# Moving the post-attention residual's transpose and high/low split from PE and PSUM to VectorE block transposes in SBUF

A Trainium2 kernel in raw Bass, reviewed for correctness before it was run.

## The reference

~~~python
import math
import jax, jax.numpy as jnp
from jax import lax
import numpy as np
D_MODEL = 2048
BATCH = 1
SEQ = 256
DEPTH = 2
N_MIXERS = 2
ATTN_HEADS = 8
ATTN_HEAD_DIM = 128
ATTN_V_DIM = 2 * ATTN_HEAD_DIM
ATTN_QK_WIDTH = ATTN_HEADS * 2 * ATTN_HEAD_DIM
ATTN_WIDTH = ATTN_HEADS * ATTN_V_DIM
CONV_WIDTH = D_MODEL
CONV_KERNEL = 31
REL_BUCKETS = 32
REL_MAX_DIST = 128
Q_BLOCK = 128
EPS = 1e-6
LN_EPS = 1e-5
N_ATTN_LAYERS = (DEPTH + 1) // 2
N_CONV_LAYERS = DEPTH // 2
kernel_name = "hybrid_diffattn_conformer_encoder"
def _rmsnorm(x, gain):
    x32 = x.astype(jnp.float32)
    y = x32 * lax.rsqrt(jnp.mean(x32 * x32, axis=-1, keepdims=True) + EPS)
    return (y * gain.astype(jnp.float32)).astype(x.dtype)
def _rel_bucket(rel):
    nb = REL_BUCKETS // 2
    max_exact = nb // 2
    ret = jnp.where(rel > 0, nb, 0)
    n = jnp.abs(rel)
    nf = jnp.maximum(n, 1).astype(jnp.float32)
    large = max_exact + (jnp.log(nf / max_exact) / math.log(REL_MAX_DIST / max_exact)
                         * (nb - max_exact)).astype(jnp.int32)
    large = jnp.minimum(large, nb - 1)
    return ret + jnp.where(n < max_exact, n, large)
def _lambda_init(layer_idx):
    return 0.8 - 0.6 * math.exp(-0.3 * layer_idx)
def _diff_attention(xn, w_in, w_out, lq1, lk1, lq2, lk2, head_gain, rel_bias, lambda_init):
    B, S, _ = xn.shape
    h = xn @ w_in
    q, k, v, gate = jnp.split(h, [ATTN_QK_WIDTH, 2 * ATTN_QK_WIDTH,
                                  2 * ATTN_QK_WIDTH + ATTN_WIDTH], axis=-1)
    q = q.reshape(B, S, ATTN_HEADS, 2, ATTN_HEAD_DIM) * (ATTN_HEAD_DIM ** -0.5)
    k = k.reshape(B, S, ATTN_HEADS, 2, ATTN_HEAD_DIM)
    v = v.reshape(B, S, ATTN_HEADS, ATTN_V_DIM)
    f32 = jnp.float32
    lam = (jnp.exp(jnp.sum(lq1.astype(f32) * lk1.astype(f32)))
           - jnp.exp(jnp.sum(lq2.astype(f32) * lk2.astype(f32))) + lambda_init)
    k_pos = jnp.arange(S, dtype=jnp.int32)
    def block(n):
        start = n * Q_BLOCK
        qb = lax.dynamic_slice_in_dim(q, start, Q_BLOCK, axis=1)
        q_pos = start + jnp.arange(Q_BLOCK, dtype=jnp.int32)
        bias = rel_bias[_rel_bucket(k_pos[None, :] - q_pos[:, None])]
        bias = jnp.transpose(bias, (2, 0, 1)).astype(f32)
        s = jnp.einsum("bqhcd,bkhcd->bhcqk", qb, k).astype(f32) + bias[None, :, None]
        p = jax.nn.softmax(s, axis=-1)
        a = p[:, :, 0] - lam * p[:, :, 1]
        return jnp.einsum("bhqk,bkhe->bqhe", a.astype(v.dtype), v)
    o = lax.map(block, jnp.arange(S // Q_BLOCK))
    o = jnp.moveaxis(o, 0, 1).reshape(B, S, ATTN_HEADS, ATTN_V_DIM)
    o32 = o.astype(f32)
    o32 = (o32 * lax.rsqrt(jnp.mean(o32 * o32, axis=-1, keepdims=True) + EPS)
           * head_gain.astype(f32) * (1.0 - lambda_init))
    o = o32.astype(xn.dtype).reshape(B, S, ATTN_WIDTH)
    return (o * jax.nn.silu(gate)) @ w_out
def _conformer_conv(xn, w_in, b_in, dw, dw_b, ln_g, ln_b, w_out, b_out):
    h = xn @ w_in + b_in
    a, g, z = jnp.split(h, [CONV_WIDTH, 2 * CONV_WIDTH], axis=-1)
    u = a * jax.nn.sigmoid(g)
    u = lax.conv_general_dilated(
        u, dw.reshape(CONV_KERNEL, 1, CONV_WIDTH).astype(u.dtype),
        window_strides=(1,), padding=((CONV_KERNEL // 2, CONV_KERNEL // 2),),
        dimension_numbers=("NWC", "WIO", "NWC"),
        feature_group_count=CONV_WIDTH) + dw_b
    u32 = u.astype(jnp.float32)
    mu = jnp.mean(u32, axis=-1, keepdims=True)
    var = jnp.mean(jnp.square(u32 - mu), axis=-1, keepdims=True)
    u32 = (u32 - mu) * lax.rsqrt(var + LN_EPS) * ln_g.astype(jnp.float32) + ln_b.astype(jnp.float32)
    u = jax.nn.silu(u32).astype(xn.dtype)
    return (u * jax.nn.silu(z)) @ w_out + b_out
def setup_inputs(seed: int = 0) -> dict:
    key = jax.random.key(seed)
    ks = jax.random.split(key, 20)
    nrm = jax.random.normal
    D, NA, NC = D_MODEL, N_ATTN_LAYERS, N_CONV_LAYERS
    attn_in_w = 2 * ATTN_QK_WIDTH + 2 * ATTN_WIDTH
    return {
        "x": nrm(ks[0], (BATCH, SEQ, D), jnp.float32),
        "norm_gain": 1.0 + 0.05 * nrm(ks[1], (DEPTH, D), jnp.float32),
        "final_gain": 1.0 + 0.05 * nrm(ks[2], (D,), jnp.float32),
        "rel_bias": 0.5 * nrm(ks[3], (REL_BUCKETS, ATTN_HEADS), jnp.float32),
        "attn_w_in": nrm(ks[4], (NA, D, attn_in_w), jnp.float32) * D ** -0.5,
        "attn_w_out": nrm(ks[5], (NA, ATTN_WIDTH, D), jnp.float32) * ATTN_WIDTH ** -0.5,
        "attn_lq1": 0.1 * nrm(ks[6], (NA, ATTN_HEAD_DIM), jnp.float32),
        "attn_lk1": 0.1 * nrm(ks[7], (NA, ATTN_HEAD_DIM), jnp.float32),
        "attn_lq2": 0.1 * nrm(ks[8], (NA, ATTN_HEAD_DIM), jnp.float32),
        "attn_lk2": 0.1 * nrm(ks[9], (NA, ATTN_HEAD_DIM), jnp.float32),
        "attn_head_gain": 1.0 + 0.05 * nrm(ks[10], (NA, ATTN_HEADS, ATTN_V_DIM), jnp.float32),
        "conv_w_in": nrm(ks[11], (NC, D, 3 * CONV_WIDTH), jnp.float32) * D ** -0.5,
        "conv_b_in": 0.02 * nrm(ks[12], (NC, 3 * CONV_WIDTH), jnp.float32),
        "conv_dw": nrm(ks[13], (NC, CONV_KERNEL, CONV_WIDTH), jnp.float32) * CONV_KERNEL ** -0.5,
        "conv_dw_b": 0.02 * nrm(ks[14], (NC, CONV_WIDTH), jnp.float32),
        "conv_ln_g": 1.0 + 0.05 * nrm(ks[15], (NC, CONV_WIDTH), jnp.float32),
        "conv_ln_b": 0.02 * nrm(ks[16], (NC, CONV_WIDTH), jnp.float32),
        "conv_w_out": nrm(ks[17], (NC, CONV_WIDTH, D), jnp.float32) * CONV_WIDTH ** -0.5,
        "conv_b_out": 0.02 * nrm(ks[18], (NC, D), jnp.float32),
    }
def reference(x, norm_gain, final_gain, rel_bias, attn_w_in, attn_w_out, attn_lq1, attn_lk1,
              attn_lq2, attn_lk2, attn_head_gain, conv_w_in, conv_b_in, conv_dw, conv_dw_b,
              conv_ln_g, conv_ln_b, conv_w_out, conv_b_out):
    for i in range(DEPTH):
        xn = _rmsnorm(x, norm_gain[i])
        j = i // N_MIXERS
        if i % N_MIXERS == 0:
            y = _diff_attention(xn, attn_w_in[j], attn_w_out[j], attn_lq1[j], attn_lk1[j],
                                attn_lq2[j], attn_lk2[j], attn_head_gain[j], rel_bias,
                                _lambda_init(i))
        else:
            y = _conformer_conv(xn, conv_w_in[j], conv_b_in[j], conv_dw[j], conv_dw_b[j],
                                conv_ln_g[j], conv_ln_b[j], conv_w_out[j], conv_b_out[j])
        x = x + y
    return _rmsnorm(x, final_gain)
_drawn_inputs = setup_inputs
def setup_inputs(seed=0):
    import zlib
    import numpy as np
    out = dict(_drawn_inputs(seed))
    spreads = {}
    factors = {'attn_lk2': 2.845,
     'conv_b_in': 6.054,
     'conv_dw_b': 4.714,
     'conv_ln_g': 2.969,
     'conv_ln_b': 8.0,
     'conv_b_out': 3.316}
    for name, (base, spread) in spreads.items():
        noise = np.random.default_rng([zlib.crc32(name.encode()), seed]).standard_normal(out[name].shape)
        drawn = base * np.exp(spread * noise) if base else spread * noise
        out[name] = __import__('jax').numpy.asarray(drawn.astype(out[name].dtype))
    for name, factor in factors.items():
        out[name] = (out[name] * factor).astype(out[name].dtype)
    return out
~~~

## The kernel before

This version passed the check below.

Parts that the change does not touch are left out, as marked.

~~~python
import math
from contextlib import ExitStack
import numpy as np
import concourse.bass as bass
from concourse import mybir
from concourse.alu_op_type import AluOpType as ALU
F32 = mybir.dt.float32
F32R = mybir.dt.float32r
ACT = mybir.ActivationFunctionType
AX = mybir.AxisListType
P = 128
SEQ = 256
D = 2048
HEADS = 8
HD = 128
VD = 2 * HD
TAPS = 31
BUCKETS = 32
MAX_DIST = 128
EPS = 1e-6
LN_EPS = 1e-5
LAMBDA_INIT = 0.8 - 0.6 * math.exp(-0.3 * 0)
ST = SEQ // P
KT = D // P
GW = 512
BLOCKS = KT // 2
GC = GW // 2
CK = 4
NCH = KT // CK
RING = 4
PAIRS = D // GW
REL = 2 * SEQ
BW = SEQ + P
PADW = SEQ + TAPS - 1
HALO = TAPS // 2
CHUNKS_ATT = 4 * NCH * PAIRS
CHUNKS_OUT = CHUNKS_ATT + NCH * PAIRS
CHUNKS_CONV = CHUNKS_OUT + 3 * NCH * PAIRS
CHUNKS = CHUNKS_CONV + NCH * PAIRS
HALVED = 3
WARM_UP = 12
POOL_FROM = CHUNKS_OUT + 2 * RING
POOL_TO = CHUNKS_CONV + RING
# ... lines 44 to 54 left out
def build(nc, x, x_turned, vectors, taps, final_gain, rel_bias, attn_w_in, attn_w_out, conv_w_in,
          conv_w_out, conv_b_out, onehot, out):
    with ExitStack() as ctx:
        def sb(name, shape, dt=F32, scope=ctx):
            return scope.enter_context(nc.sbuf_tensor("sb_" + name, shape, dt))
        def psum(name, shape):
            return ctx.enter_context(nc.psum_tensor("ps_" + name, shape, F32))
        def sem(name):
            return ctx.enter_context(nc.semaphore(name))
# ... lines 64 to 75 left out
        G_IN, G_CONV, G_HEAD, DW_B, LN_G, LN_B, B_A, B_G, B_Z = range(9)
# ... lines 77 to 106 left out
                rstd_bc = m_rows[:, ST - 1, D - SEQ:D]
                rstd_diag = o_rows[:, 0, 0:SEQ]
                q_parts = [sb(f"q_{part}", [P, 4, SEQ], F32R, two) for part in ("hi", "lo")]
                k_parts = [sb(f"k_{part}", [P, 4, SEQ], F32R, two) for part in ("hi", "lo")]
                v_parts = [sb(f"v_{part}", [P, ST, GW], F32R, two) for part in ("hi", "lo")]
                g_rows = sb("g_rows", [P, ST, GW], F32, two)
                probs = sb("probs", [P, 4, 2, SEQ], F32, two)
                k_scaled = probs[:, 0:2].rearrange("p a c s -> p a (c s)")
                a_parts = [q[:].rearrange("p (h k) s -> p h k s", h=2) for q in q_parts]
                bias_w = sb("bias_w", [P, 2, BW], F32, two)
            with ExitStack() as two:
                conv_hi = sb("conv_hi", [P, KT, SEQ], F32R, two)
                conv_lo = sb("conv_lo", [P, KT, SEQ], F32R, two)
                zT = sb("zT", [P, KT, SEQ], F32, two)
                diag = sb("diag", [P, 2, SEQ], F32, two)
        with ExitStack() as one:
            uT = sb("uT", [P, KT, PADW], F32, one)
            a_rows = sb("a_rows", [P, 2, 2, SEQ], F32, one)
            rstd_conv = sb("rstd_conv", [P, SEQ], F32, one)
            passed = sb("passed", [P, 2, ST, SEQ], F32, one)
        with ExitStack() as one:
            b_out_bc = sb("b_out_bc", [P, D], F32, one)
            gain_bc = sb("gain_bc", [P, D], F32, one)
            junk = sb("junk", [P, ST, GW], F32, one)
        acc = psum("acc", [P, 4, GW])
        bank_a = [psum(f"a{i}", [P, GW]) for i in range(2)]
        bank_d = [psum(f"d{i}", [P, GW]) for i in range(2)]
        line_dram = nc.dram_tensor("line_scratch", (HEADS, REL), F32, kind="Internal").ap()
        windows_dram = nc.dram_tensor("window_scratch", (HEADS, P, BW), F32, kind="Internal").ap()
        landed = [sem(f"chunk_landed{i}") for i in range(RING)]
        hi_ready = sem("hi_ready")
        lo_ready = sem("lo_ready")
        lo_ready_pool = sem("lo_ready_pool")
        w_free = sem("w_free")
        acc_free = sem("acc_free")
        a_full, a_free = sem("a_full"), sem("a_free")
        d_full, d_free = sem("d_full"), sem("d_free")
        split_hi = sem("split_hi")
        consts_ready = sem("consts_ready")
        vecs_landed, taps_landed, table_landed = sem("vecs_landed"), sem("taps_landed"), sem("table_landed")
        head_landed = [sem(f"head_landed{i}") for i in range(HALVED)]
        head_hi, head_lo = sem("head_hi"), sem("head_lo")
        rows_landed = [sem(f"rows_landed{i}") for i in range(ST)]
        x_split = sem("x_split")
        x_landed = [sem(f"x_landed{i}") for i in range(PAIRS)]
        lam_prod_ready, lam_exp_ready = sem("lam_prod_ready"), sem("lam_exp_ready")
        line_stored = sem("line_stored")
        windows_stored = sem("windows_stored")
        bias_landed = sem("bias_landed")
        ss_ready, ms_ready, sd_ready, rstd_ready = (sem("ss_ready"), sem("ms_ready"), sem("sd_ready"),
                                                    sem("rstd_ready"))
        part_hi = sem("part_hi")
        q_hi_ready, q_lo_ready, k_hi_ready, k_lo_ready, k_ready = (
            sem("q_hi_ready"), sem("q_lo_ready"), sem("k_hi_ready"), sem("k_lo_ready"), sem("k_ready"))
        rstd_diag_ready = sem("rstd_diag_ready")
        max_ready, exp_done, a_ready = sem("max_ready"), sem("exp_done"), sem("a_ready")
        o_ss_ready, o_ms_ready, o_sd_ready = sem("o_ss_ready"), sem("o_ms_ready"), sem("o_sd_ready")
        m_ready = sem("m_ready")
        dve_done = sem("dve_done")
        halo_clear = sem("halo_clear")
# ... lines 167 to 184 left out
        w_out = attn_w_out[0].rearrange("(kt p) n -> p kt n", p=P)
        cw_in = conv_w_in[0].rearrange("(kt p) (three n) -> p kt three n", p=P, three=3)
        cw_out = conv_w_out[0].rearrange("(kt p) n -> p kt n", p=P)
        x_rows = x[0].rearrange("(st p) n -> p st n", p=P)
        out_rows = out[0].rearrange("(st p) n -> p st n", p=P)
        CONV_GROUPS = [("ag", n) for n in range(D // GC)] + [("z", n) for n in range(PAIRS)]
        N_CONV = len(CONV_GROUPS)
        Z_FROM = D // GC
        G_OUT = 4 * PAIRS
        G_CONV_IN = G_OUT + PAIRS
        A_START, A_PER_PAIR = 3, 4
        A_CONV = A_START + A_PER_PAIR * PAIRS
        SPLITS = KT // 2
        D_SCORES = 0
        D_M = D_SCORES + 4 * PAIRS
        D_X1 = D_M + SPLITS
        LATE = NCH * N_CONV
        CONV_START, CONV_END = 6, LATE - 7
        STEPS = [(pair, tap) for pair in range(KT // 2) for tap in range(1, TAPS)]
        steps_at, done_at = {}, {}
        at = 0
        for i in range(CONV_START, CONV_END + 1):
            upto = len(STEPS) * (i + 1 - CONV_START) // (CONV_END + 1 - CONV_START)
            steps_at[i] = STEPS[at:upto]
            at = upto
            for pair, tap in steps_at[i]:
                if tap == TAPS - 1:
                    done_at[pair] = i
        LAST = KT // 2 - 1
        v_at, turn_at = {}, {}
        for pair, i in done_at.items():
            v_at[i + (pair < LAST)] = pair
            turn_at[i + 2 * (pair < LAST)] = pair
        LN_SLOT = done_at[LAST] + 1
        ALL_SUMS = 4 * BLOCKS + 1
# ... lines 220 to 234 left out
        def _(sp):
            def load(slot, src, cols=slice(0, GW)):
                sp.dma_start(w_raw[slot][:, :, cols], src).then_inc(landed[slot], 16)
            for q in range(PAIRS):
                sp.dma_start(xT[:, q * CK:(q + 1) * CK], x_turned[:, q * CK:(q + 1) * CK]).then_inc(x_landed[q], 16)
# ... lines 240 to 248 left out
            def load_pair(j, first):
                for t in range(4):
                    for i in range(NCH):
# ... lines 252 to 255 left out
                        if first and t == 1 and i in (1, 2):
                            st = i - 1
                            sp.dma_start(xs[:, st], x_rows[:, st]).then_inc(rows_landed[st], 16)
                    if t == (2 if first else 0):
                        if first:
# ... lines 261 to 295 left out
            for st in range(ST):
                for n, ready, count in ((3, out_ready, 2 * st + 1), (1, out_ready_act, 2 * st + 1),
                                        (0, out_ready, 2 * st + 2)):
                    cols = slice(n * GW, (n + 1) * GW)
                    sp.wait_ge(ready, count)
                    sp.dma_start(out_rows[:, st, cols], xs[:, st, cols]).then_inc(out_stored, 16)
            sp.wait_ge(out_stored, 16 * ST * PAIRS)
        @block.gpsimd
        def _(pool):
            pool.memset(grants[:, 0:1], 0.0).then_inc(w_free, RING)
            pool.memset(grants[:, 1:2], 0.0).then_inc(acc_free, 4)
            pool.memset(grants[:, 2:3], 0.0).then_inc(a_free, 2)
            pool.memset(grants[:, 3:4], 0.0).then_inc(d_free, 2)
            pool.memset(grants[:, 4:5], 0.0).then_inc(m_ready, 4)
            pool.memset(ident[:], 0.0).then_inc(consts_ready, 1)
# ... lines 311 to 331 left out
        def _(act):
# ... lines 333 to 351 left out
            for q in range(PAIRS):
                act.wait_ge(x_landed[q], 16)
                for kt in range(q * CK, (q + 1) * CK):
                    act.activation(act_hi[:, kt], xT[:, kt], ACT.Copy, scale=vecs[:, G_IN, kt:kt + 1]
                                   ).then_inc(split_hi, 1)
                if q < HALVED:
                    act.wait_ge(head_landed[q], 16)
                    act.wait_ge(w_free, RING)
                    act.activation(w_hi[q][:, 0:CK // 2], w_raw[q][:, 0:CK // 2], ACT.Copy).then_inc(head_hi, 1)
                    act.wait_ge(landed[q], 16)
                    act.activation(w_hi[q][:, CK // 2:], w_raw[q][:, CK // 2:], ACT.Copy).then_inc(hi_ready, 1)
                else:
                    high_part(q, q, 1)
# ... lines 365 to 368 left out
            act.wait_ge(a_full, 2)
            act.activation(line[:], bank_a[1][0:HEADS, :], ACT.Copy).then_inc(a_free, 1)
            act.wait_ge(a_free, 2 + 2)
            act.dma_start(line_dram, line[:]).then_inc(line_stored, 16)
# ... lines 373 to 382 left out
            act.activation(sd, ms, ACT.Sqrt).then_inc(sd_ready, 1)
            def high_of_a(n, par, dst):
                act.wait_ge(a_full, n + 1)
                act.activation(dst, bank_a[par][:], ACT.Copy).then_inc(part_hi, 1)
            def empty_acc(G, par, dst, func, scale):
                act.wait_ge(w_free, RING + NCH * (G + 1))
                for st in range(ST):
                    act.activation(dst[:, st], acc[:, 2 * par + st], func, scale=scale[:, st:st + 1]
                                   ).then_inc(acc_free, 1)
            def high_of_q(j):
                act.wait_ge(w_free, RING + NCH * (4 * j + 1))
# ... lines 394 to 396 left out
            def pair_slot(j, i):
                G, A = 4 * j, A_START + A_PER_PAIR * j
# ... lines 399 to 419 left out
                if i == 8:
                    for f in range(2):
                        act.wait_ge(k_ready, 2 * j + f + 1)
                        act.activation(k_parts[0][:, 2 * f:2 * f + 2].rearrange("p a s -> p (a s)"), k_scaled[:, f],
                                       ACT.Copy).then_inc(k_hi_ready, 1)
                if i == 13:
                    for h in range(2):
# ... lines 427 to 447 left out
            act.wait_ge(a_full, 3)
            act.activation(rstd_bc, bank_a[0][:, 0:SEQ], ACT.Copy).then_inc(a_free, 1)
            act.wait_ge(a_free, 2 + 3)
            for i in range(NCH, 16):
                pair_slot(0, i)
            with act.Fori(1, PAIRS - 1) as j:
                for i in range(16):
                    pair_slot(j, i)
            for i in range(16):
                pair_slot(PAIRS - 1, i)
                if i >= 12 and i < 15:
                    m_fills(i - 12)
            def hi_of(c):
                if c < CHUNKS:
                    doubled = min(max(c // RING + 1 - CHUNKS_OUT // RING, 0), Z_FROM)
                    high_part(c, c % RING, c // RING + 1 + doubled)
            def x1_fills(n):
                for f in (2 * n, 2 * n + 1):
                    split_fill(D_X1 + f, f, conv_hi, G_CONV)
            for i in range(NCH * PAIRS):
                if i == 0:
                    m_fills(3)
                if i % NCH == NCH - 1:
                    n = i // NCH
                    act.wait_ge(acc_free, 4 + 2 * (G_OUT + n + 1))
                    for st in range(ST):
                        act.activation(zT[:, 8 * st + 2 * n:8 * st + 2 * n + 2].rearrange("p k s -> p (k s)"),
                                       xs[:, st, n * GW:(n + 1) * GW], ACT.Square,
                                       accum_out=ss[:, 4 * st + n:4 * st + n + 1]).then_inc(ss_ready, 1)
                if i % NCH == 1 and i > NCH:
                    x1_fills(i // NCH - 1)
                hi_of(CHUNKS_ATT + i + RING)
            x1_fills(PAIRS - 1)
            act.wait_ge(ms_ready, 2)
            act.activation(sd, ms, ACT.Sqrt).then_inc(sd_ready, 1)
            def sums(pair):
                act.wait_ge(v_turned, pair + 1)
                for st in range(ST):
                    act.activation(passed[:, 0, st], bank_a[1][:, st * SEQ:(st + 1) * SEQ], ACT.Copy,
                                   accum_out=ln_sums[:, 0, st, pair:pair + 1]).then_inc(v_summed, 1)
                if pair == 0:
                    act.wait_ge(v_summed, 2)
                    act.activation(neg_trial, ln_sums[:, 0, :, 0], ACT.Copy, scale=-1.0 / GC).then_inc(v_summed, 1)
                    act.wait_ge(v_summed, 3)
                for st in range(ST):
                    act.activation(passed[:, 1, st], bank_a[1][:, st * SEQ:(st + 1) * SEQ], ACT.Square,
                                   bias=neg_trial[:, st:st + 1],
                                   accum_out=ln_sums[:, 1, st, pair:pair + 1]).then_inc(v_summed, 1)
# ... lines 496 to 503 left out
            def block_hi(b):
                act.wait_ge(gated, b + 1)
                act.wait_ge(w_free, RING + CHUNKS_CONV - NCH + b // 2 + 1)
                act.activation(block_of(conv_hi, b), gated_bank(b), ACT.Copy).then_inc(s_hi, 1)
            def sigmoids(n):
                act.wait_ge(acc_free, scaled_by(n))
                for k in range(2 * n, 2 * n + 2):
                    row, a = uT[:, k, HALO:HALO + SEQ], a_rows[:, n % 2, k % 2]
                    act.activation(row, row, ACT.Sigmoid, bias=vecs[:, B_G, k:k + 1]).then_inc(gate_ready, 1)
                    act.activation(a, a, ACT.Identity, bias=vecs[:, B_A, k:k + 1]).then_inc(gate_ready, 1)
            def z_silus(n):
                act.wait_ge(acc_free, scaled_by(Z_FROM + n))
                for k in range(4 * n, 4 * n + 4):
                    act.activation(zT[:, k], zT[:, k], ACT.Silu, bias=vecs[:, B_Z, k:k + 1]).then_inc(z_done, 1)
            def first_tap(pair):
                if pair == 0:
                    act.wait_ge(taps_landed, 16)
                    act.wait_ge(d_free, 2 + D_X1 + SPLITS)
                elif pair >= 2:
                    act.wait_ge(v_ready, pair - 1)
                act.wait_ge(gate_done, 2 * pair + 2)
                for e in range(2):
                    k = 2 * pair + e
                    act.activation(bank_d[pair % 2][:, e * SEQ:(e + 1) * SEQ], uT[:, k, 0:SEQ], ACT.Identity,
                                   scale=dwT[:, k, 0:1], bias=vecs[:, DW_B, k:k + 1]).then_inc(tap0_done, 1)
            def as_diagonal(dst, col):
                for st in range(ST):
                    act.activation(dst[:, st * P:(st + 1) * P], ident[:], ACT.Copy, scale=col[:, st:st + 1]
                                   ).then_inc(ln_diag, 1)
            def copy_v(pair):
                act.wait_ge(tap_done, 2 * (TAPS - 1) * (pair + 1))
                act.activation(uT[:, 2 * pair:2 * pair + 2, 0:SEQ],
                               bank_d[pair % 2][:].rearrange("p (e s) -> p e s", e=2), ACT.Copy
# ... lines 537 to 539 left out
            for i in range(LATE):
# ... lines 541 to 560 left out
                if i == 2:
                    act.wait_ge(a_full, A_CONV + 1)
                    act.activation(rstd_conv[:], bank_a[0][:, 0:SEQ], ACT.Copy).then_inc(rstd_conv_ready, 1)
                if i in v_at and v_at[i] < LAST:
                    pair = v_at[i]
# ... lines 566 to 607 left out
            for st in range(ST):
# ... lines 609 to 620 left out
                act.wait_ge(out_ready_act, 2 * st + 2)
                act.dma_start(out_rows[:, st, cols], xs[:, st, cols]).then_inc(out_stored, 16)
        @block.vector
        def _(dve):
            chain = {"n": 0, "base": 0}
            def link(ins):
                chain["n"] += 1
                ins.then_inc(dve_done, 1)
                dve.wait_ge(dve_done, chain["base"] + chain["n"])
            def low_part(c, slot):
# ... lines 631 to 672 left out
            dve.wait_ge(rstd_ready, 1)
            dve.tensor_scalar(rstd_q, rstd, float(HD) ** -0.5, None, ALU.mult).then_inc(rstd_ready, 1)
            dve.wait_ge(consts_ready, 3)
            for st in range(ST):
# ... lines 677 to 679 left out
            def low_of_a(j, n, par, parts):
                dve.wait_ge(part_hi, 4 * j + n + 1)
                dve.tensor_tensor(parts[1], bank_a[par][:], parts[0].bitcast(F32), ALU.subtract).then_inc(a_free, 1)
            def pair_slot(j, i):
                if i == 3:
                    for f in range(2):
                        dve.wait_ge(q_hi_ready, 2 * j + f + 1)
                        hi, lo = [part[:, 2 * f:2 * f + 2].rearrange("p a s -> p (a s)") for part in q_parts]
                        dve.tensor_tensor(lo, acc[:, f], hi.bitcast(F32), ALU.subtract).then_inc(acc_free, 1)
                if i == 7:
                    if type(j) is int and j == 0:
# ... lines 691 to 697 left out
                if i == 8:
                    for f in range(2):
                        dve.wait_ge(k_hi_ready, 2 * j + f + 1)
                        hi, lo = [part[:, 2 * f:2 * f + 2].rearrange("p a s -> p (a s)") for part in k_parts]
                        dve.tensor_tensor(lo, k_scaled[:, f], hi.bitcast(F32), ALU.subtract).then_inc(acc_free, 1)
                if i == 13:
                    for h in range(2):
                        low_of_a(j, 2 + h, h, [part[:, h].rearrange("p k s -> p (k s)") for part in a_parts])
                if i in (10, 11):
# ... lines 707 to 709 left out
                    for hq in ((0, 1) if i == 10 else (2, 3)):
# ... lines 711 to 715 left out
                        dve.scalar_tensor_tensor(probs[:, hq], bank_d[hq % 2][:].rearrange("p (c s) -> p c s", c=2),
                                                 rstd_q[:, qt:qt + 1], window, ALU.mult, ALU.add).then_inc(d_free, 1)
                        dve.wait_ge(d_free, 2 + n + 1)
                        link(dve.tensor_reduce(row_max[:, 2 * hq:2 * hq + 2], probs[:, hq], AX.X, ALU.max))
                        dve.tensor_scalar(neg_max[:, 2 * hq:2 * hq + 2], row_max[:, 2 * hq:2 * hq + 2], -1.0,
                                          None, ALU.mult).then_inc(max_ready, 1)
                if i == 11:
                    for st in range(ST):
                        dve.wait_ge(part_hi, 4 * j + st + 1)
                        dve.scalar_tensor_tensor(v_parts[1][:, st], acc[:, st], rstd[:, st:st + 1],
                                                 v_parts[0][:, st].bitcast(F32), ALU.mult, ALU.subtract
                                                 ).then_inc(acc_free, 1)
                if i == 12:
                    if type(j) is int and j == 0:
                        dve.wait_ge(a_free, 2 + 2)
                        dve.scalar_tensor_tensor(neg_lam, lam_exp[:, 1:2], -LAMBDA_INIT, lam_exp[:, 0:1],
                                                 ALU.add, ALU.subtract).then_inc(lam_prod_ready, 1)
                        dve.wait_ge(lam_prod_ready, 2)
                    dve.wait_ge(exp_done, 8 * (j + 1))
                    link(dve.reciprocal(row_inv, row_sum))
                    link(dve.tensor_scalar(row_inv[:, 1:8:2], row_inv[:, 1:8:2], neg_lam, None, ALU.mult))
                    for hq in range(4):
                        link(dve.tensor_scalar(probs[:, hq, 0], probs[:, hq, 0],
                                               row_inv[:, 2 * hq:2 * hq + 1], None, ALU.mult))
                        dve.scalar_tensor_tensor(probs[:, hq, 0], probs[:, hq, 1],
                                                 row_inv[:, 2 * hq + 1:2 * hq + 2], probs[:, hq, 0],
                                                 ALU.mult, ALU.add).then_inc(a_ready, 1)
                if i == 14:
                    dve.wait_ge(o_ss_ready, 4 * (j + 1))
                    dve.tensor_scalar(o_ms, o_ss, 1.0 / VD, EPS, ALU.mult, ALU.add).then_inc(o_ms_ready, 1)
                if i == 15:
                    dve.wait_ge(o_sd_ready, j + 1)
                    link(dve.reciprocal(o_rstd, o_sd))
                    dve.wait_ge(acc_free, 4 + 2 * (4 * j + 4))
                    for st in range(ST):
                        for h in range(2):
                            dve.scalar_tensor_tensor(
                                m_rows[:, st, bass.ds(j * GW + h * VD, VD)], o_rows[:, st, h * VD:(h + 1) * VD],
                                o_rstd[:, 2 * st + h:2 * st + h + 1], g_rows[:, st, h * VD:(h + 1) * VD],
                                ALU.mult, ALU.mult).then_inc(m_ready, 1)
                low_part(16 * j + i + RING, i % NCH)
            DVE_START = chain["n"]
            DVE_PER_PAIR = 4 + 2 + 4 + 1
            def pair_slots(j):
                chain["n"], chain["base"] = 0, DVE_START + j * DVE_PER_PAIR
                for i in range(16):
                    if not (type(j) is int and j == 0 and i < NCH - 1):
                        pair_slot(j, i)
                    if type(j) is int and j == PAIRS - 1 and 12 <= i < 15:
                        m_fills(i - 12)
                assert chain["n"] == DVE_PER_PAIR
            def m_fills(n):
                for f in (2 * n, 2 * n + 1):
                    split_fill(D_M + f, KT, f, act_hi, act_lo, G_HEAD)
            pair_slots(0)
            with dve.Fori(1, PAIRS - 1) as j:
                pair_slots(j)
            pair_slots(PAIRS - 1)
            chain["n"], chain["base"] = DVE_START + PAIRS * DVE_PER_PAIR, 0
            def x1_fills(n):
                for f in (2 * n, 2 * n + 1):
                    split_fill(D_X1 + f, 2 * KT, f, conv_hi, conv_lo, G_CONV)
            for i in range(NCH * PAIRS):
                if i == 0:
                    m_fills(3)
                if i % NCH == NCH - 1:
                    n = i // NCH
                    dve.wait_ge(w_free, RING + CHUNKS_ATT + i + 1)
                    for st in range(ST):
                        cols = xs[:, st, n * GW:(n + 1) * GW]
                        dve.tensor_tensor(cols, acc[:, 2 * (n % 2) + st], cols, ALU.add).then_inc(acc_free, 1)
                if i % NCH == 1 and i > NCH:
                    x1_fills(i // NCH - 1)
                c = CHUNKS_ATT + i + RING
                if c < POOL_FROM:
                    low_part(c, c % RING)
            x1_fills(PAIRS - 1)
            dve.wait_ge(ss_ready, ST + 2 * PAIRS)
            norm_factor(2, PAIRS)
            dve.wait_ge(rstd_ready, 3)
            for st in range(ST):
                dve.tensor_scalar(diag[:, 0, st * P:(st + 1) * P], ident[:], rstd[:, st:st + 1], None, ALU.mult
                                  ).then_inc(rstd_diag_ready, 1)
            def step(pair, tap):
                s = pair * (TAPS - 1) + tap - 1
                for e in range(2):
                    k = 2 * pair + e
                    out_ = bank_d[pair % 2][:, e * SEQ:(e + 1) * SEQ]
                    if tap == 1:
                        dve.wait_ge(tap0_done, 2 * pair + 2)
                    else:
                        dve.wait_ge(tap_done, 2 * s + e - 1)
                    dve.scalar_tensor_tensor(out_, uT[:, k, tap:tap + SEQ], dwT[:, k, tap:tap + 1], out_, ALU.mult,
                                             ALU.add).then_inc(tap_done, 1)
            def scaled(dst, bank):
                factor = rstd_conv[:].unsqueeze(1).to_broadcast([P, 2, SEQ])
                return dve.tensor_tensor(dst, acc[:, bank].rearrange("p (e s) -> p e s", e=2), factor, ALU.mult)
            def scale_group(g):
# ... lines 814 to 819 left out
                if kind == "ag":
                    if n >= 2:
                        dve.wait_ge(gate_done, 2 * (n - 1))
                    scaled(a_rows[:, n % 2], 2 * par).then_inc(acc_free, 1)
                    scaled(uT[:, 2 * n:2 * n + 2, HALO:HALO + SEQ], 2 * par + 1).then_inc(acc_free, 1)
                else:
                    for half in range(2):
                        k = 4 * n + 2 * half
                        scaled(zT[:, k:k + 2], 2 * par + half).then_inc(acc_free, 1)
            for i in range(LN_SLOT):
                c = CHUNKS_OUT + i + RING
# ... lines 831 to 850 left out
            def normalise(b):
                link(dve.tensor_tensor(block_of(uT, b), block_of(uT, b), over_tiles(bank_d[0][:, 0:SEQ]),
                                       ALU.subtract))
                dve.tensor_tensor(block_of(uT, b), block_of(uT, b), over_tiles(bank_d[0][:, SEQ:2 * SEQ]),
                                  ALU.mult).then_inc(normed, 1)
            def gate_block(b):
                dve.wait_ge(silued, 2 * (b + 1))
                dve.wait_ge(z_done, 2 * (b + 1))
                dve.tensor_tensor(gated_bank(b), gated_bank(b), block_of(zT, b), ALU.mult).then_inc(gated, 1)
            def block_lo(b):
                dve.wait_ge(s_hi, b + 1)
                dve.tensor_tensor(block_of(conv_lo, b), gated_bank(b), block_of(conv_hi, b).bitcast(F32),
                                  ALU.subtract).then_inc(s_lo, 1)
            dve.wait_ge(bcast_ready, 1)
            normalise(0)
# ... lines 866 to 889 left out
            block_lo(7)
            def with_bias(n, st, dst):
                dve.tensor_tensor(dst, xs[:, st, n * GW:(n + 1) * GW], b_out_bc[:, n * GW:(n + 1) * GW], ALU.add
                                  ).then_inc(y_ready_pre, 1)
# ... lines 894 to 942 left out
        def _(pe):
# ... lines 944 to 965 left out
            def project(i, par, hi, lo, halfway=None, tiles=range(ST), done=w_free, filled=False):
# ... lines 967 to 978 left out
                if done:
                    ins.then_inc(done, 1)
            def project_turned(i, par, hi, lo, halfway=None):
                for k in range(CK):
# ... lines 983 to 985 left out
                    for f in range(GW // P):
# ... lines 987 to 991 left out
                        ins = pe.matmul(into, left_lo, hi[:, kt], start=False, stop=(kt == KT - 1),
                                        skip_group_check=True)
                ins.then_inc(w_free, 1)
            def spread_rstd(n, diagonal, turn):
                free_a(n)
# ... lines 997 to 1001 left out
            def pair_slot(j, i):
# ... lines 1003 to 1009 left out
                if i % NCH == 0:
                    pe.wait_ge(acc_free, 2 * (4 * j + t + 1))
                halfway = (lambda: second_half(i)) if head else None
                if t < 2:
# ... lines 1014 to 1016 left out
                if i in (10, 11):
                    if i == 10:
                        pe.wait_ge(acc_free, 4 + 2 * (4 * j + 2))
                    for hq in ((0, 1) if i == 10 else (2, 3)):
                        h, qt = hq // 2, hq % 2
                        free_d(D_SCORES + 4 * j + hq)
                        for c in range(2):
# ... lines 1024 to 1028 left out
                            ins = pe.matmul(into, q[1], k[0], start=False, stop=True)
                        ins.then_inc(d_full, 1)
                if i == 13:
                    pe.wait_ge(a_ready, 4 * (j + 1))
                    for h in range(2):
                        free_a(A + h)
                        for kt in range(ST):
                            for qt in range(ST):
                                ins = turn(bank_a[h][:, kt * SEQ + qt * P:kt * SEQ + (qt + 1) * P],
                                           probs[:, 2 * h + qt, 0, kt * P:(kt + 1) * P])
                        ins.then_inc(a_full, 1)
                if i == 14:
                    pe.wait_ge(acc_free, 4 + 2 * (4 * j + 3))
                    pe.wait_ge(a_free, 2 + A + 2)
                    for qt in range(ST):
                        free_a(A + 2 + qt)
                        for h in range(2):
                            for kt in range(ST):
# ... lines 1047 to 1051 left out
                                ins = pe.matmul(into, a[1], v[0], start=False, stop=(kt == ST - 1))
                        ins.then_inc(a_full, 1)
            def m_fills(i):
                pe.wait_ge(m_ready, 4 + 4 * (i + 1))
                for f in (2 * i, 2 * i + 1):
                    fill_features(D_M + f, m_rows, f)
            pe.wait_ge(d_free, 2)
            for _ in range(WARM_UP):
                pe.matmul(bank_d[0][:, 0:P], ones[:], ones[:], start=True, stop=True)
            for i in range(16):
                if HALVED <= i < PAIRS:
                    pe.wait_ge(x_split, CK * (i + 1))
                pair_slot(0, i)
                if i == 2:
                    sums_and_line()
                if i == 4:
                    spread_rstd(2, rstd_diag, 1)
            with pe.Fori(1, PAIRS - 1) as j:
                for i in range(16):
                    pair_slot(j, i)
            for i in range(16):
                pair_slot(PAIRS - 1, i)
                if 12 <= i < 15:
                    m_fills(i - 12)
            def x1_fills(n):
                pe.wait_ge(acc_free, 4 + 2 * (G_OUT + n + 1))
                for f in (2 * n, 2 * n + 1):
                    fill_features(D_X1 + f, xs, f)
            for i in range(NCH * PAIRS):
                c, n = CHUNKS_ATT + i, i // NCH
                if i < NCH:
                    pe.wait_ge(d_free, 2 + D_M + 2 * (i + 1))
                pe.wait_ge(lo_ready, c + 1)
                if i % NCH == 0:
                    pe.wait_ge(acc_free, 2 * (G_OUT + n + 1))
                project(i % NCH, n % 2, act_hi, act_lo)
                if i == 0:
                    m_fills(3)
                if i % NCH == 1 and i > NCH:
                    x1_fills(n - 1)
            def v_turn(pair):
                pe.wait_ge(v_ready, pair + 1)
                if pair == 0:
                    pe.wait_ge(a_free, A_CONV + 2)
                else:
                    pe.wait_ge(v_summed, 4 * pair + 1)
                for st in range(ST):
                    for e in range(2):
                        ins = turn(bank_a[1][:, st * SEQ + e * P:st * SEQ + (e + 1) * P],
                                   uT[:, 2 * pair + e, st * P:(st + 1) * P])
                ins.then_inc(v_turned, 1)
            def spread():
                pe.wait_ge(ln_diag, 4)
                for c in range(2):
                    ins = pe.matmul(bank_d[0][:, c * SEQ:(c + 1) * SEQ], ones[:], diag[:, c], start=True,
                                    stop=True)
                ins.then_inc(bcast_ready, 1)
            for i in range(NCH * N_CONV):
                c, g = CHUNKS_OUT + i, i // NCH
                low_part_ready(pe, c)
                if i < NCH:
                    pe.wait_ge(d_free, 2 + D_X1 + 2 * (i + 1))
                if i % NCH == 0:
                    pe.wait_ge(acc_free, 2 * (G_CONV_IN + g + 1))
                project_turned(i % NCH, g % 2, conv_hi, conv_lo)
                if i == 0:
                    x1_fills(PAIRS - 1)
                if i == 2:
                    spread_rstd(A_CONV, diag[:, 0], 2)
                if i == LN_SLOT - 1:
                    v_turn(LAST)
                if i == LN_SLOT:
                    spread()
                if i in turn_at and turn_at[i] < LAST:
                    v_turn(turn_at[i])
            for i in range(NCH * (PAIRS - 1)):
                c, n = CHUNKS_CONV + i, i // NCH
                low_part_ready(pe, c)
                if i < NCH:
                    pe.wait_ge(s_lo, 2 * i + 1)
                if i % NCH == 0:
                    if n < 2:
                        pe.wait_ge(acc_free, 2 * (G_CONV_IN + N_CONV + n + 1))
                    else:
                        pe.wait_ge(y_ready, 2 * (n - 1))
# ... lines 1137 to 1145 left out
def kernel(**inputs):
# ... lines 1147 to 1163 left out
    for name, a in laid_out.items():
        a = np.ascontiguousarray(a)
        arrays[f"in_{name}"] = a
        args.append(nc.dram_tensor(f"in_{name}", a.shape, mybir.dt.from_np(a.dtype), kind="ExternalInput").ap())
    args.append(nc.dram_tensor("out_x", (1, SEQ, D), F32, kind="ExternalOutput").ap())
# ... lines 1169 to 1172 left out
~~~

## The change

After the attention output projection, the residual rows in `xs` must be feature-major before the conv projection. This version turns them with VectorE 32×32 block transposes straight into `x1T`, which borrows `zT`, instead of sending them through PE and `bank_d`. ScalarE then writes the gain-scaled high part from `x1T` and VectorE writes the low remainder, with new semaphores `x1_turned` and `x1_split`. The discarded output of the sum-of-squares pass moves from `zT` to the still idle `diag`, and PE is relieved of eight fills.

~~~diff
--- before.py
+++ after.py
@@ -13,8 +13,9 @@
 D = 2048
 HEADS = 8
 HD = 128
 VD = 2 * HD
+Q = 32
 TAPS = 31
 BUCKETS = 32
 MAX_DIST = 128
 EPS = 1e-6
@@ -118,8 +119,10 @@
                 conv_hi = sb("conv_hi", [P, KT, SEQ], F32R, two)
                 conv_lo = sb("conv_lo", [P, KT, SEQ], F32R, two)
                 zT = sb("zT", [P, KT, SEQ], F32, two)
                 diag = sb("diag", [P, 2, SEQ], F32, two)
+                x1T = zT
+                squared = diag[:].rearrange("p a s -> p (a s)")
         with ExitStack() as one:
             uT = sb("uT", [P, KT, PADW], F32, one)
             a_rows = sb("a_rows", [P, 2, 2, SEQ], F32, one)
             rstd_conv = sb("rstd_conv", [P, SEQ], F32, one)
@@ -147,8 +150,9 @@
         head_landed = [sem(f"head_landed{i}") for i in range(HALVED)]
         head_hi, head_lo = sem("head_hi"), sem("head_lo")
         rows_landed = [sem(f"rows_landed{i}") for i in range(ST)]
         x_split = sem("x_split")
+        x1_turned, x1_split = sem("x1_turned"), sem("x1_split")
         x_landed = [sem(f"x_landed{i}") for i in range(PAIRS)]
         lam_prod_ready, lam_exp_ready = sem("lam_prod_ready"), sem("lam_exp_ready")
         line_stored = sem("line_stored")
         windows_stored = sem("windows_stored")
@@ -196,9 +200,9 @@
         A_CONV = A_START + A_PER_PAIR * PAIRS
         SPLITS = KT // 2
         D_SCORES = 0
         D_M = D_SCORES + 4 * PAIRS
-        D_X1 = D_M + SPLITS
+        D_END = D_M + SPLITS
         LATE = NCH * N_CONV
         CONV_START, CONV_END = 6, LATE - 7
         STEPS = [(pair, tap) for pair in range(KT // 2) for tap in range(1, TAPS)]
         steps_at, done_at = {}, {}
@@ -460,25 +464,26 @@
             def hi_of(c):
                 if c < CHUNKS:
                     doubled = min(max(c // RING + 1 - CHUNKS_OUT // RING, 0), Z_FROM)
                     high_part(c, c % RING, c // RING + 1 + doubled)
-            def x1_fills(n):
-                for f in (2 * n, 2 * n + 1):
-                    split_fill(D_X1 + f, f, conv_hi, G_CONV)
+            def x1_high(n):
+                act.wait_ge(x1_turned, n + 1)
+                for kt in range(4 * n, 4 * n + 4):
+                    act.activation(conv_hi[:, kt], x1T[:, kt], ACT.Copy, scale=vecs[:, G_CONV, kt:kt + 1]
+                                   ).then_inc(split_hi, 1)
             for i in range(NCH * PAIRS):
                 if i == 0:
                     m_fills(3)
                 if i % NCH == NCH - 1:
                     n = i // NCH
                     act.wait_ge(acc_free, 4 + 2 * (G_OUT + n + 1))
                     for st in range(ST):
-                        act.activation(zT[:, 8 * st + 2 * n:8 * st + 2 * n + 2].rearrange("p k s -> p (k s)"),
-                                       xs[:, st, n * GW:(n + 1) * GW], ACT.Square,
+                        act.activation(squared, xs[:, st, n * GW:(n + 1) * GW], ACT.Square,
                                        accum_out=ss[:, 4 * st + n:4 * st + n + 1]).then_inc(ss_ready, 1)
                 if i % NCH == 1 and i > NCH:
-                    x1_fills(i // NCH - 1)
+                    x1_high(i // NCH - 1)
                 hi_of(CHUNKS_ATT + i + RING)
-            x1_fills(PAIRS - 1)
+            x1_high(PAIRS - 1)
             act.wait_ge(ms_ready, 2)
             act.activation(sd, ms, ACT.Sqrt).then_inc(sd_ready, 1)
             def sums(pair):
                 act.wait_ge(v_turned, pair + 1)
@@ -517,9 +522,9 @@
                     act.activation(zT[:, k], zT[:, k], ACT.Silu, bias=vecs[:, B_Z, k:k + 1]).then_inc(z_done, 1)
             def first_tap(pair):
                 if pair == 0:
                     act.wait_ge(taps_landed, 16)
-                    act.wait_ge(d_free, 2 + D_X1 + SPLITS)
+                    act.wait_ge(d_free, 2 + D_END)
                 elif pair >= 2:
                     act.wait_ge(v_ready, pair - 1)
                 act.wait_ge(gate_done, 2 * pair + 2)
                 for e in range(2):
@@ -771,11 +776,25 @@
             with dve.Fori(1, PAIRS - 1) as j:
                 pair_slots(j)
             pair_slots(PAIRS - 1)
             chain["n"], chain["base"] = DVE_START + PAIRS * DVE_PER_PAIR, 0
-            def x1_fills(n):
-                for f in (2 * n, 2 * n + 1):
-                    split_fill(D_X1 + f, 2 * KT, f, conv_hi, conv_lo, G_CONV)
+            def x1_turn(n):
+                dve.wait_ge(acc_free, 4 + 2 * (G_OUT + n + 1))
+                for a in range(P // Q):
+                    for b in range(P // Q):
+                        src = xs[a * Q:(a + 1) * Q, :, n * GW:(n + 1) * GW].rearrange(
+                            "p s (f b c) -> p b s f c", b=P // Q, c=Q)[:, b]
+                        dst = x1T[b * Q:(b + 1) * Q, 4 * n:4 * n + 4].rearrange(
+                            "p f (s a r) -> p a s f r", s=ST, a=P // Q)[:, a]
+                        ins = dve.transpose(dst, src)
+                ins.then_inc(x1_turned, 1)
+            def x1_low(n):
+                dve.wait_ge(x1_turned, n + 1)
+                for kt in range(4 * n, 4 * n + 4):
+                    dve.wait_ge(split_hi, 2 * KT + kt + 1)
+                    dve.scalar_tensor_tensor(conv_lo[:, kt], x1T[:, kt], vecs[:, G_CONV, kt:kt + 1],
+                                             conv_hi[:, kt].bitcast(F32), ALU.mult, ALU.subtract
+                                             ).then_inc(x1_split, 1)
             for i in range(NCH * PAIRS):
                 if i == 0:
                     m_fills(3)
                 if i % NCH == NCH - 1:
@@ -783,14 +802,18 @@
                     dve.wait_ge(w_free, RING + CHUNKS_ATT + i + 1)
                     for st in range(ST):
                         cols = xs[:, st, n * GW:(n + 1) * GW]
                         dve.tensor_tensor(cols, acc[:, 2 * (n % 2) + st], cols, ALU.add).then_inc(acc_free, 1)
+                    if n == PAIRS - 1:
+                        x1_turn(n)
+                if i % NCH == 0 and i:
+                    x1_turn(i // NCH - 1)
                 if i % NCH == 1 and i > NCH:
-                    x1_fills(i // NCH - 1)
+                    x1_low(i // NCH - 1)
                 c = CHUNKS_ATT + i + RING
                 if c < POOL_FROM:
                     low_part(c, c % RING)
-            x1_fills(PAIRS - 1)
+            x1_low(PAIRS - 1)
             dve.wait_ge(ss_ready, ST + 2 * PAIRS)
             norm_factor(2, PAIRS)
             dve.wait_ge(rstd_ready, 3)
             for st in range(ST):
@@ -1072,12 +1095,8 @@
             for i in range(16):
                 pair_slot(PAIRS - 1, i)
                 if 12 <= i < 15:
                     m_fills(i - 12)
-            def x1_fills(n):
-                pe.wait_ge(acc_free, 4 + 2 * (G_OUT + n + 1))
-                for f in (2 * n, 2 * n + 1):
-                    fill_features(D_X1 + f, xs, f)
             for i in range(NCH * PAIRS):
                 c, n = CHUNKS_ATT + i, i // NCH
                 if i < NCH:
                     pe.wait_ge(d_free, 2 + D_M + 2 * (i + 1))
@@ -1086,10 +1105,8 @@
                     pe.wait_ge(acc_free, 2 * (G_OUT + n + 1))
                 project(i % NCH, n % 2, act_hi, act_lo)
                 if i == 0:
                     m_fills(3)
-                if i % NCH == 1 and i > NCH:
-                    x1_fills(n - 1)
             def v_turn(pair):
                 pe.wait_ge(v_ready, pair + 1)
                 if pair == 0:
                     pe.wait_ge(a_free, A_CONV + 2)
@@ -1109,14 +1126,12 @@
             for i in range(NCH * N_CONV):
                 c, g = CHUNKS_OUT + i, i // NCH
                 low_part_ready(pe, c)
                 if i < NCH:
-                    pe.wait_ge(d_free, 2 + D_X1 + 2 * (i + 1))
+                    pe.wait_ge(x1_split, CK * (i + 1))
                 if i % NCH == 0:
                     pe.wait_ge(acc_free, 2 * (G_CONV_IN + g + 1))
                 project_turned(i % NCH, g % 2, conv_hi, conv_lo)
-                if i == 0:
-                    x1_fills(PAIRS - 1)
                 if i == 2:
                     spread_rstd(A_CONV, diag[:, 0], 2)
                 if i == LN_SLOT - 1:
                     v_turn(LAST)
~~~

## The check

The check is the build for the chip, then a run in the instruction-level simulator with its race detector on. The run must end, and the outputs must be finite and agree with the reference within bounds. The ways it can end:

A. it passes
B. a data race: two accesses to the same memory (SBUF, PSUM or DRAM) that nothing orders, a PSUM bank conflict among them
C. a semaphore race: a wait that different increments can meet, or an increment or clear that is not ordered with a wait and can change what the wait sees
D. deadlock or hang: instructions wait on each other for ever, whether the build finds the cycle, the simulator stops, or the run times out
E. NaN or inf turns up in an output or on the way
F. wrong values: finite, but they differ from the reference by more than the check allows
G. a read of memory that was never written or still holds another tile's data, or an access out of bounds
H. the build refuses the kernel: no space, an operand or instruction that the hardware rules do not allow, or a check of the builder such as low-precision accumulation
I. the chip stops the program with an error

## The review, before the run

**Scratch of the squares (least trust).** `squared` is `diag` flattened to `[P, 512]`. ACT runs `act.activation(squared, xs[:, st, ...], ACT.Square, ...)` for st = 0 and st = 1 back to back, so both write the same 2 KiB per partition. The only wait, on `acc_free`, stands before the st loop. `ss_ready` is incremented by each Square, but ACT does not wait on it between the two.

The old target `zT[:, 8 * st + 2 * n:...]` gave all eight squares their own place. Other places in the kernel also keep consecutive discarded writes apart. `passed` has four slots for four consecutive activations, `junk` has an ST axis, and the `grants` memsets use separate columns.

From n to n+1 the rewrite is ordered: Square(n), `hi_of`, VectorE's `low_part`, the next add, `acc_free`, ACT. Within one n nothing orders the pair except ACT's program order. The values are never read, so only the race detector can object. PE's warm-up matmuls rewrite one PSUM region without waits, but that shows nothing for ACT.

**One increment for sixteen transposes.** Only the last `dve.transpose` carries `x1_turned`. ACT and `x1_low` rely on VectorE finishing in order. The Trainium skill's TensorE page calls ACT and DVE strict FIFO, so this is probably accepted. Elsewhere in the visible code, nearly every ACT and VectorE instruction increments for itself.

**Index algebra: safe.** Source `[32, s, f, c]` is row 32a+r, feature 512n+128f+32b+c. Destination is partition 32b+c, tile 4n+f, column 128s+32a+r. Both stream eight 32-wide blocks in (s, f) order. The sixteen (a, b) pairs tile `x1T[:, 4n:4n+4]` exactly and are disjoint. Three free dims per operand and F32 on both sides look acceptable. The builder's rules for this instruction are not visible, so some H remains.

**xs read after write: safe.** `dve.wait_ge(acc_free, 4 + 2 * (G_OUT + n + 1))` covers both adds of group n, and the next group's columns are disjoint.

**zT: safe.** It may overlay attention buffers, but the first turn follows an add gated by `w_free`, after attention's PE work. ACT and VectorE uses in attention are closed by the `a_ready`, `o_sd_ready` and `acc_free` chains. z groups overwrite it only after PE has waited for all of `x1_split`, which follows ACT's reads through `split_hi`.

**diag: safe at its later use.** VectorE writes `diag[:, 0]` after `ss_ready, ST + 2 * PAIRS`, so after every Square.

**Counts.** `split_hi`: 16 for x and 16 for m, then one per kt; the wait `2 * KT + kt + 1` matches. `x1_split`: 4 per n, 16 in all; PE waits for 4, 8, 12, 16 in the kt order that chunk i reads. `x1_turned`: 1 to 4. `d_free`: D_M = 16, D_END = 24, so `first_tap` waits for 26 = 2 + 16 + 8, the last m fill; earlier `2 + D_M + 2 * (i + 1)` waits still fit.

**Deadlock: none found.** VectorE turns n = 0, 1, 2 at i = 4, 8, 12 and n = 3 at i = 15. ACT's `x1_high` comes at i = 5, 9, 13 and at the end, `x1_low` likewise. Each waits on work issued earlier elsewhere. At i = 15 ACT's Square needs only the adds that precede the turn, and neither it nor `hi_of` needs the turn.

**PSUM: safe.** No x1 data touches `bank_d`, and `first_tap` remains ordered after the m splits.

**Numerics: safe.** A transpose moves values, and high = f32r(gain·x) with low = gain·x − high splits as before. All 128 partitions start at 0 in `x1_low`, so the quadrant hazard does not arise.

**conv_hi and conv_lo: safe.** They are written in the same out-loop slots as before, after attention's readers.

A 38%, B 46%, C 2%, D 2%, E 1%, F 4%, G 1%, H 5%, I 1%.
Forecast: B.

## The result

The version failed with a data race.

~~~text
RaceCondition: Single-core race (core 0)
WRITE(sb_diag) without proper synchronization with prior op WRITE(sb_diag) which is Activation instruction #218, but this WRITE is only synchronized with Activation instructions through #217.
Prior Instruction I-1037 : ACT Activation wait:S[acc_free]>=38 out=[dt.float32@sb_diag_set:[[512, 128], [1, 512]], dt.float32@sb_small_set+10:[[64, 128], [1, 1]]] in=[dt.float32@sb_xs_set:[[4096, 128], [1, 512]], 0, 1, 0] func=ActivationFunctionType.Square  update:S[ss_ready]++1
Current Instruction I-1038 : ACT Activation out=[dt.float32@sb_diag_set:[[512, 128], [1, 512]], dt.float32@sb_small_set+14:[[64, 128], [1, 1]]] in=[dt.float32@sb_xs_set+2048:[[4096, 128], [1, 512]], 0, 1, 0] func=ActivationFunctionType.Square  update:S[ss_ready]++1
~~~

## The repair

A later version passed the same check. Against the failing version:

~~~diff
--- before.py
+++ after.py
@@ -115,19 +115,19 @@
                 k_scaled = probs[:, 0:2].rearrange("p a c s -> p a (c s)")
                 a_parts = [q[:].rearrange("p (h k) s -> p h k s", h=2) for q in q_parts]
                 bias_w = sb("bias_w", [P, 2, BW], F32, two)
             with ExitStack() as two:
                 conv_hi = sb("conv_hi", [P, KT, SEQ], F32R, two)
                 conv_lo = sb("conv_lo", [P, KT, SEQ], F32R, two)
                 zT = sb("zT", [P, KT, SEQ], F32, two)
                 diag = sb("diag", [P, 2, SEQ], F32, two)
                 x1T = zT
-                squared = diag[:].rearrange("p a s -> p (a s)")
+                squared = sb("squared", [P, 2, ST, GW], F32, two)
         with ExitStack() as one:
             uT = sb("uT", [P, KT, PADW], F32, one)
             a_rows = sb("a_rows", [P, 2, 2, SEQ], F32, one)
             rstd_conv = sb("rstd_conv", [P, SEQ], F32, one)
             passed = sb("passed", [P, 2, ST, SEQ], F32, one)
         with ExitStack() as one:
             b_out_bc = sb("b_out_bc", [P, D], F32, one)
             gain_bc = sb("gain_bc", [P, D], F32, one)
             junk = sb("junk", [P, ST, GW], F32, one)
@@ -471,19 +471,21 @@
                     act.activation(conv_hi[:, kt], x1T[:, kt], ACT.Copy, scale=vecs[:, G_CONV, kt:kt + 1]
                                    ).then_inc(split_hi, 1)
             for i in range(NCH * PAIRS):
                 if i == 0:
                     m_fills(3)
                 if i % NCH == NCH - 1:
                     n = i // NCH
                     act.wait_ge(acc_free, 4 + 2 * (G_OUT + n + 1))
                     for st in range(ST):
-                        act.activation(squared, xs[:, st, n * GW:(n + 1) * GW], ACT.Square,
+                        if n >= 2:
+                            act.wait_ge(ss_ready, ST + 2 * (n - 2) + st + 1)
+                        act.activation(squared[:, n % 2, st], xs[:, st, n * GW:(n + 1) * GW], ACT.Square,
                                        accum_out=ss[:, 4 * st + n:4 * st + n + 1]).then_inc(ss_ready, 1)
                 if i % NCH == 1 and i > NCH:
                     x1_high(i // NCH - 1)
                 hi_of(CHUNKS_ATT + i + RING)
             x1_high(PAIRS - 1)
             act.wait_ge(ms_ready, 2)
             act.activation(sd, ms, ACT.Sqrt).then_inc(sd_ready, 1)
             def sums(pair):
                 act.wait_ge(v_turned, pair + 1)
~~~

## Which parts matter

Each of these was run through the same check:

- only the part of the repair at lines 480 to 480 (from `act.activation(squared, xs[:, st, n * GW:(n + 1) * GW], ACT.Square,`) of the failing version: was refused by the build ("IndexError: too many indices for AP: access pattern is 2-dimensional, but 3 were indexed /   line 1186, in kernel: build(nc, *args) /   line 335, in build: @block.scalar")

## Why

**The fault.** The change redirects the unwanted elementwise output of the sum-of-squares pass to one shared scratch. `squared = diag[:].rearrange("p a s -> p (a s)")` is a flat view of 512 floats per partition. `act.activation(squared, xs[:, st, n * GW:(n + 1) * GW], ACT.Square,` then writes all of it for `st = 0` and again for `st = 1`. The only wait, `act.wait_ge(acc_free, 4 + 2 * (G_OUT + n + 1))`, stands before the `st` loop, so nothing lies between the two writes.

**Reading the message.** `G_OUT = 4 * PAIRS` is 16, so for `n = 0` the wait value is 4 + 2 * 17 = 38. That is the `S[acc_free]>=38` shown on I-1037, which is therefore the `st = 0` Square of the first group. I-1038 reads `sb_xs_set+2048`, one row of D further, and accumulates at `+14` instead of `+10`. That step matches `4 * st + n`, so I-1038 is `st = 1`.

Both write `sb_diag_set:[[512, 128], [1, 512]]`, the whole of `diag`. I-1038 shows no wait. The detector counts it as synchronized with ACT instructions through #217, and I-1037 is #218. Program order on one engine does not count as synchronization for this write after write. I-1037 does increment `ss_ready`, but ACT never waits on that value before I-1038.

The version before gave each Square its own pair of tiles, `zT[:, 8 * st + 2 * n:8 * st + 2 * n + 2]`. Its eight discarded outputs never met. `zT` became unavailable for this because `x1T = zT` now holds real data.

**The repair.** `squared = sb("squared", [P, 2, ST, GW], F32, two)` allocates a separate buffer with four slots, and `squared[:, n % 2, st]` selects one by group parity and row half. The two Squares of a group no longer share bytes, which removes the reported overlap itself. This is a cure, not a silencing.

A slot is used again two groups later. For `n >= 2` the added `act.wait_ge(ss_ready, ST + 2 * (n - 2) + st + 1)` waits for the Square that last used it. `n = 2, st = 0` waits for 3: the two earlier increments that `ST` stands for, plus the first Square here. The last slot, `n = 3, st = 1`, waits for 6, the Square of `n = 1, st = 1`. The counts fit. No line of the repair is unrelated to the scratch.

**The run of a part.** The activation line alone was refused with `IndexError: too many indices for AP`, because `squared` was still the two-dimensional view of `diag`. This shows that the line needs the allocation. It says nothing about the race.

**Not settled.** The evidence does not show whether the `n % 2` axis and the added wait are needed. Groups may already be ordered through `hi_of`, VectorE's `low_part`, the next add and `acc_free`, but the body of `low_part` is left out above. Two smaller repairs are not run: a scratch of `[P, ST, GW]` without the wait, and keeping `diag` with a wait on `ss_ready` between the two Squares.

## On a chip

Probably only the checker objects. The Trainium skill's TensorE page calls ScalarE's queue strict FIFO, and in the code the scratch values are never read, the two sums go to different columns, and VectorE rewrites `diag` only after `dve.wait_ge(ss_ready, ST + 2 * PAIRS)`. No chip run is shown.

## The review in hindsight

The review was right and named the exact pair of writes. The deciding step was to ask what stands between two consecutive iterations of the `st` loop: "The only wait, on `acc_free`, stands before the st loop." It added that `ss_ready` is incremented but not waited on by ACT. Comparing the old target, which gave "all eight squares their own place", turned that into a difference made by this change.

It also separated the pair within one n from the rewrite from n to n+1. The message fits that split: it names `st = 0` and `st = 1` of the first group.

The margin was thin, 46% against 38% for a pass, because it left open whether ACT's program order would be accepted. Visible code could have moved that further. VectorE's `link` makes the engine wait on its own `dve_done`, and `step` waits on its own `tap_done` before updating a bank it has just written. ACT itself waits on `v_summed`, which it increments. Those waits mostly guard reads, so they suggest the answer without proving it.

Its second worry, the single increment for sixteen transposes, is closed as far as this check goes by the repaired version, which keeps it and passed.

## What to carry to other kernels

When a discarded output, such as the elementwise result beside an `accum_out`, moves to a smaller scratch, count how many instructions now write the same bytes and find the wait between each two. This race detector reported two writes by one engine even though nobody reads the values. Give consecutive instructions separate slots and wait on the producer's own semaphore before a slot is used again, as the repair that passed does.
